# Transformer layer: two gated feed-forwards, retention and attention mixers, gated embedding

A Trainium2 kernel in Tile, and a series of changes to it. Each change is traced through the code, then its result is given.

`layer` runs a gated feed-forward, the mixers, a second gated feed-forward and a gated embedding over 256 tokens, with a normalization after each part. Activations and weight chunks are split into high and low `F32R` halves, and plain units or seven-product `Seven` units add their products into the eight PSUM banks of tag "ps". Weights, forms and columns share 46 tiles of tag "slot"; `plan`, `take` and `done` fix the order in which weight units are used, and `slots_for_weights` sets their share. Small jobs wait in the list `side`: `along(n, job)` puts a job at place `n`, and each `run_side` takes one place from the front, which decides where the job's instructions stand in the code. Tile derives the waits between engines from that order, so a read that stands before its write is not ordered behind it.

## The inputs

The reference program's inputs, by name, type and shape:

~~~text
x: float32 [1, 256, 2048]
p: float32 [1, 1, 256, 256]
positions: int32 [1, 256]
ln_g: float32 [1, 4, 2048]
ln_b: float32 [1, 4, 2048]
w_ffn1_gu: float32 [1, 2048, 11264]
w_ffn1_down: float32 [1, 5632, 2048]
w_in: float32 [1, 2048, 11776]
ret_gn_g: float32 [1, 2048]
att_sinks: float32 [1, 16]
w_ret_out: float32 [1, 2048, 2048]
w_att_out: float32 [1, 1024, 2048]
w_mix_out: float32 [1, 2048, 2048]
w_ffn2_gu: float32 [1, 2048, 11264]
w_ffn2_down: float32 [1, 5632, 2048]
w_ple_gate: float32 [1, 2048, 2048]
w_ple_proj: float32 [1, 256, 2048]
~~~

## The kernel

This version passes the check below. Parts that the changes do not touch are left out, as marked.

~~~python
from contextlib import ExitStack
import concourse.bass as bass
import concourse.tile as tile
from concourse import mybir
from concourse._compat import with_exitstack
from concourse.masks import make_identity
F32 = mybir.dt.float32
F32R = mybir.dt.float32r
I32 = mybir.dt.int32
U16 = mybir.dt.uint16
AF = mybir.ActivationFunctionType
ALU = mybir.AluOpType
PSUM = bass.MemoryType.PSUM
P = 128
S = 256
D = 2048
FF = 5632
HR, DK, DV = 8, 128, 256
HA, HKV, DH = 16, 4, 64
WINDOW = 128
ALPHA = 2.0**0.25
LN_EPS = 1e-5
GN_EPS = 1e-5
KD = D // P
KF = FF // P
HELD_MIX = 4
FRONT = 6
WARM = 19
BUSY = 12, 2
FRONT_PAIRS = 3
HELD_PAIRS = 2, 3
SLOTS = 46
SEVEN = (0, 1, 2, 3)
AHEAD = {1: (4, 5), 2: (4,), 3: (4, 5), 4: (4,), 5: (4, 5), 7: (4, 5)}
AHEAD_SLOTS = 32
LATE = {"f1": 9, "f2": 6}
SEVEN_DOWN = (6, 7, 8, 9)
DOWN = {
    "f1": ("TTPTTPPSTSTSPSTSPSPSPP", "PTSTSTSPSPSPSPSPSPPPPP"),
    "f2": ("TTPTTPSTSTSPSTSPSPSPSP", "PTSTSTSPSPSPSPSPSPPPPP"),
}
FORMS_AT = (2, 6, 10, 14)
CONVERT_AT = {0: 2, 2: 3, 3: 6, 6: 4, 8: 7, 10: 5, 11: 8, 14: 9, 16: 10}
BIG = 3.0e38
MAGIC = 12582912.0
INV_2PI = 0.15915494309189535
TWO_PI = (6.283203125, -1.7814338207244873e-05, -3.4824552130885422e-09, 2.489120021209601e-13)
@with_exitstack
def layer(ctx: ExitStack, tc: tile.TileContext, io):
    nc = tc.nc
    sync, act, dve, pool, pe = nc.sync, nc.scalar, nc.vector, nc.gpsimd, nc.tensor
    const = ctx.enter_context(tc.tile_pool(name="const", bufs=1))
    big = ctx.enter_context(tc.tile_pool(name="big", bufs=1))
    slots = ctx.enter_context(tc.tile_pool(name="slots", bufs=SLOTS))
    small = ctx.enter_context(tc.tile_pool(name="small", bufs=3))
    dram = ctx.enter_context(tc.tile_pool(name="dram", bufs=1, space=bass.MemoryType.DRAM))
    psum = ctx.enter_context(tc.tile_pool(name="psum", bufs=8, space=PSUM))
    def bank(name):
        return psum.tile([P, 512], F32, tag="ps", name=name)
    def banks(name):
        return [bank(name + str(j)) for j in range(2)]
    def slot(shape, dt, name):
        return slots.tile(shape, dt, tag="slot", name=name)
    def half(name):
        return slot([P, 2, 256], F32, name)
# ... lines 66 to 77 left out
    def split(dst_hi, dst_lo, src, lo_engine=None):
        act.copy(dst_hi, src)
        (lo_engine or dve).tensor_tensor(dst_lo, src, dst_hi, ALU.subtract)
    class Chunk:
# ... lines 82 to 90 left out
        def make_hi(self):
            self.hi, self.lo = (slot(list(self.raw.shape), F32R, w + self.name) for w in "hl")
        def make_part(self, at):
            split(self.hi[:, :, at], self.lo[:, :, at], self.raw[:, :, at])
        def begin(self):
            self.hi = slot(list(self.raw.shape), F32R, "h" + self.name)
            act.copy(self.hi, self.raw)
# ... lines 98 to 100 left out
        def transfer(self):
            self.lo = slot(list(self.raw.shape), F32R, "l" + self.name)
            act.mul(self.lo, self.raw, -1.0)
            pool.dma_start(self.lo, self.raw.bitcast(F32R), accum_op=ALU.add)
        def of(self, v, kk):
            if self.paired:
                return v.rearrange("p g (k n) -> p g k n", k=2)[:, :, kk, :]
            return v[:, kk, :]
        def shaped(self, x):
            return x.rearrange("p (g n) -> p g n", g=2) if self.paired else x
        def columns(self, kk):
            return self.of(self.hi, kk), self.of(self.lo, kk)
    class Unit:
        begun, begins, lead = False, 1, 1
    class Single(Unit):
        loads, makes, keeps, time = 1, 2, 2, 12
        def __init__(self, key):
            self.key = key
        def load(self, **how):
            self.chunk = Chunk(self.key, **how)
        def begin(self):
            self.chunk.begin()
        def make(self):
            self.chunk.end()
    class Transferred(Single):
        lead = 3
        def begin(self):
            self.chunk.transfer()
        def make(self):
            self.chunk.begin()
    class Seven(Unit):
        loads, makes, keeps, time, begins = 2, 6, 7, 21, 2
        def __init__(self, key, other):
            self.key, self.other = key, other
        def load(self):
            self.a, self.b = Chunk(self.key), Chunk(self.other)
        def begin(self):
            a, b = self.a, self.b
            a.begin()
            self.both = slot([P, 2, 512], F32R, "b" + a.name)
            self.h22, self.l22 = (a.shaped(self.both[:, e]) for e in range(2))
            act.copy(self.h22, b.of(b.raw, 1))
        def make(self):
            a, b = self.a, self.b
            nm = a.name
# ... lines 146 to 166 left out
    class Prepared(Seven):
        loads, makes, keeps, time = 6, 3, 7, 21
        def load(self):
# ... lines 170 to 173 left out
            for w, v in zip(("hu", "lu", "hv", "lv"), put_by_sums.pop(self.key)):
                t = slot([P, 2, 512], F32R, w + self.a.name)
                sync.dma_start(t.bitcast(F32), v)
                self.sums.append(t)
        def begin(self):
            a = self.a
            a.begin()
            self.both = slot([P, 2, 512], F32R, "b" + a.name)
            self.h22, self.l22 = (a.shaped(self.both[:, e]) for e in range(2))
            act.copy(self.h22, self.b)
        def make(self):
            self.a.end()
            dve.tensor_tensor(self.l22, self.b, self.h22, ALU.subtract)
            self.parts_are(*self.sums)
    def sums_ahead(items, wait, every):
        def pause():
            for _ in range(every):
                yield
# ... lines 192 to 194 left out
        for j, (key, _) in enumerate(items):
# ... lines 196 to 201 left out
            away = [dram.tile([P, 2, 512], F32, name=f"{w}{a.name}") for w in ("hud", "lud", "hvd", "lvd")]
# ... lines 203 to 223 left out
    def fill(must=False):
        while True:
# ... lines 226 to 239 left out
            return
    def begin(u):
        u.begun = True
        u.begin()
        u.loads, u.makes = u.loads + u.begins, u.makes - u.begins
        room["used"] += u.begins
    def make_next():
# ... lines 247 to 255 left out
        ready.append(u)
    def take(key):
        if not ready:
            fill(True)
        u = ready.pop(0)
        assert u.key == key, (u.key, key)
        return u
    def done(u):
        room["used"] -= u.keeps
        fill()
    def slots_for_weights(n, ahead=45, far=90):
        room.update(slots=n, ahead=ahead, far=far)
    def quiet(on):
        room["quiet"] = on
    side = []
    lazy = []
    idle = lambda: None
    def run_side(n=1):
        for _ in range(n):
            if side:
                side.pop(0)()
        if lazy and next(lazy[0], "end") == "end":
            lazy.pop(0)
    def features_chunk(key, n_k, rhs, ps):
# ... lines 280 to 307 left out
        run_side()
    def features_out(groups, n_k, rhs, before=None):
        for c in range(n_k // 4):
            if before is not None:
# ... lines 312 to 315 left out
        def __init__(self, ap, n):
            self.ap, self.n, self.left = ap, n, n
# ... lines 318 to 327 left out
    def half_of(a, t):
        return tuple(x[:, t * P : (t + 1) * P] for x in a)
    def tokens_chunk(chunk, k0, lhs, sums, ts, kks=(0, 1)):
        for kk in kks:
            for t in ts:
                sums[t].add(half_of(lhs(k0 + kk), t), chunk.columns(kk))
    def tokens_out(key, n_k, lhs, ps, n=512, before=None):
        nk = 1024 // n
        sums = [Sum(ps[t][:, :n], n_k) for t in range(2)]
        for c in range(n_k // nk):
# ... lines 338 to 342 left out
            run_side()
    def block_units(units, keys):
        for kind, p in units:
            if kind in "PT":
                plan.extend((Transferred if kind == "T" and n else Single)(keys(n, p)) for n in range(2))
            else:
                plan.append((Seven if kind == "S" else Prepared)(keys(0, p), keys(1, p)))
    def block(name, units, keys, lhs, forms, sums, fold, before=None, extra=None):
        sevens = [p for kind, p in units if kind not in "PT"]
        if sevens:
            p1, p6, p7, q5 = (Sum(b, len(sevens)) for b in extra or seven_banks(name))
        for j, (kind, p) in enumerate(units):
            if before is not None:
                before(j)
            if kind in "PT":
                for n in range(2):
                    u = take(keys(n, p))
                    tokens_chunk(u.chunk, 2 * p, lhs, [sums[t][n] for t in range(2)], (0, 1))
                    done(u)
                    run_side()
                continue
            u = take(keys(0, p))
            a11, a12 = (half_of(lhs(2 * p + e), 0) for e in range(2))
            a22 = half_of(lhs(2 * p + 1), 1)
            f5, f6, f7, f3 = forms(p)
            q2, q3, q4 = sums[0][0], sums[0][1], sums[1][0]
            steps = [
                (p1, a11, u.b11), (q2, a12, u.b21), (q3, f3, u.b22), (q5, f5, u.t1),
                (p7, f7, u.t3), (p6, f6, u.t2), (q4, a22, u.t4),
            ]
            if p == sevens[-1]:
                steps = [steps[j] for j in (0, 3, 5, 4, 1, 2, 6)]
            for to, left, right in steps:
                to.add(left, right)
            done(u)
            run_side()
            if p == sevens[-1]:
                fold(p1.ap, p6.ap, p7.ap, q5.ap)
    def seven_banks(name):
        return [bank(f"{name}s{j}") for j in range(4)]
    def seven_forms(full, hi, lo):
        a11, a21 = (full[:, 0::2, t * P : (t + 1) * P] for t in range(2))
        a12, a22 = (full[:, 1::2, t * P : (t + 1) * P] for t in range(2))
        raw = slot([P, 8, P], F32, "sums")
        f5, f6, f7, f3 = (raw[:, 2 * j : 2 * j + 2, :] for j in range(4))
        dve.tensor_tensor(f5, a21, a22, ALU.subtract)
        dve.tensor_tensor(f7, a11, a21, ALU.subtract)
        dve.tensor_tensor(f6, f5, a11, ALU.subtract)
        dve.tensor_tensor(f3, a12, f6, ALU.add)
        act.copy(hi, raw)
        along(0, lambda: dve.tensor_tensor(lo, raw, hi, ALU.subtract))
        return lambda e: [(hi[:, 2 * j + e, :], lo[:, 2 * j + e, :]) for j in range(4)]
# ... lines 395 to 400 left out
    def forms_of(parts, name):
        hi, lo = (slot([P, 8, P], F32R, name + w) for w in "hl")
        return seven_forms(whole(parts, name + "w"), hi, lo)
    def units_of(order, sevens, ahead=()):
        sevens, ahead = list(sevens), list(ahead)
        plain = [p for p in range(KD // 2) if p not in sevens + ahead]
        of = {"S": sevens, "D": ahead, "P": plain, "T": plain}
        return [(kind, of[kind].pop(0)) for kind in order]
    def block_sums(ps, units, n_k):
        s = sum(kind == "S" for kind, p in units)
        return [[Sum(ps[t][n], n_k - (2 * s if t and n else s)) for n in range(2)] for t in range(2)]
    def seven_common(p1, p6, p7, q5):
        e, w = slot([P, 2, 512], F32, "eve"), slot([P, 2, 512], F32, "evw")
        act.copy(e[:, 0], p1)
        dve.tensor_tensor(w[:, 0], e[:, 0], p6, ALU.add)
        dve.tensor_tensor(e[:, 1], w[:, 0], p7, ALU.add)
        dve.tensor_tensor(w[:, 0], q5, w[:, 0], ALU.subtract)
        dve.tensor_tensor(w[:, 1], q5, e[:, 1], ALU.subtract)
        return e, w
    def plan_features(keys, n_k):
        for c in range(n_k // 4):
            for key in keys:
                plan.append(Single(key + (c,)))
    def plan_tokens(key, n_k, nk=2):
        for c in range(n_k // nk):
            plan.append(Single(key + (c,)))
    def paired_out(key, n_k, lhs, ps, before=None):
        sums = [Sum(ps[t], n_k) for t in range(2)]
        for c in range(n_k // 2):
# ... lines 430 to 455 left out
    def rsqrt(dst, var, n, eps):
        v = small.tile([P, 2, n], F32, tag=f"nv{n}", name="nv")
# ... lines 458 to 461 left out
        s = small.tile([P, n], I32, tag=f"ns{n}", name="ns", bufs=2)
        dve.tensor_scalar(s, v[:, 0].bitcast(I32), 1, None, ALU.logical_shift_right)
        y = small.tile([P, n], I32, tag=f"ny{n}", name="ny", bufs=2)
        dve.tensor_scalar(y, s, -1.0, float(0x5F3759DF - 2**31), ALU.mult, ALU.add)
        def square(cur, w, name):
            b = small.tile([P, n], F32, tag=f"nb{n}", name=name)
# ... lines 468 to 475 left out
        q = small.tile([P, n], F32, tag=f"nq{n}", name="nq")
        dve.scalar_tensor_tensor(q, h, 10.0 / 3.0, h, ALU.subtract, ALU.mult)
        y1 = small.tile([P, n], F32, tag=f"nc{n}", name="ncur")
# ... lines 479 to 481 left out
    def ln_vectors(i):
        out = []
        for name in ("ln_g", "ln_b"):
            for hf in range(2):
                v = slot([P, 1024], F32, f"{name}{i}_{hf}")
                sync.dma_start(
                    v, io[name][0, i : i + 1, hf * 1024 : (hf + 1) * 1024].broadcast_to([P, 1024])
                )
                out.append(v)
        return out[:2], out[2:]
    def ln_stats(stats, i, t, eps):
        mv = small.tile([P, 2], F32, tag="mv", name=f"mv{i}{t}")
        dve.bn_aggr(mv, stats.rearrange("p a b -> p (a b)"))
        rstd = small.tile([P, 1], F32, tag="rstd", name=f"rstd{i}{t}")
        rsqrt(rstd, mv[:, 1:2], 1, eps)
        return mv, rstd
    def ln_stats_by_root(stats, i, t, eps, between):
        mv = small.tile([P, 2], F32, tag="mv", name=f"mv{i}{t}")
        dve.bn_aggr(mv, stats.rearrange("p a b -> p (a b)"))
        root = small.tile([P, 1], F32, tag="nq1", name="nroot")
        act.activation(root, mv[:, 1:2], AF.Sqrt, bias=roots[eps], scale=4.0)
        v = small.tile([P, 1], F32, tag="nb1", name="nv")
        dve.tensor_scalar(v, mv[:, 1:2], eps, -4.0, ALU.add, ALU.mult)
        between(mv)
        cur = small.tile([P, 1], F32, tag="nc1", name="ncur")
        dve.reciprocal(cur, root)
        b = small.tile([P, 1], F32, tag="nh1", name="nb")
        dve.tensor_scalar(b, cur, cur, v, ALU.mult, ALU.mult)
        rstd = small.tile([P, 1], F32, tag="rstd", name=f"rstd{i}{t}")
        dve.scalar_tensor_tensor(rstd, b, 3.0, cur, ALU.add, ALU.mult)
        return mv, rstd
    def table_of(f):
        act.activation(warm, warm, f)
# ... lines 515 to 522 left out
    def ln_normal(y, t, mv, rstd, g, b, k0, nk):
        ln_center(y, t, mv, g, k0, nk)
        ln_scale(y, t, rstd, b, k0, nk)
    def ln_turn(y, t, i, new, k0, nk, keep=None):
        ps = bank(f"lnps{i}{t}{k0}").rearrange("p (a b) -> p a b", a=4)[:, :nk]
        for j in range(nk):
# ... lines 529 to 536 left out
    class Norm:
        def __init__(self, cols, sums, combine, y, stats, i, eps, keepers, away, put_off):
            self.cols, self.sums, self.combine, self.y, self.stats = cols, sums, combine, y, stats
            self.i, self.eps, self.away, self.put_off = i, eps, away, put_off
# ... lines 541 to 550 left out
        def normal(self, t):
# ... lines 552 to 560 left out
            ln_normal(self.y, t, *self.mvr[t], g, b, 2, 2)
        def more(self, t, c):
            ln_normal(self.y, t, *self.mvr[t], *self.vectors, 4 * c, 4)
        def turn(self, t, c):
            args = self.y, t, self.i, self.new
            if c < 3 and (t, c + 1) != self.put_off:
                self.more(t, c + 1)
            self.sums_behind()
            if c == 0:
                for k0 in (0, 2):
                    ln_turn(*args, k0, 2, self.keep.get(c))
            else:
                ln_turn(*args, 4 * c, 4, self.keep.get(c))
        def follow(self, n, events):
            while events and events[0][0] == n:
                what = events.pop(0)[1]
                if what == "sums":
                    self.normal(1)
                elif what == "make":
                    make_next()
                elif what == "more":
                    self.more(*self.put_off)
                elif what == "go":
                    quiet(False)
                elif what == "part":
                    self.part()
                else:
                    self.turned.append(what)
                    self.turn(*what)
        def run(self, steps, lhs, events, blks=(), calm=2):
            self.vectors = vectors.pop()
            table_of(AF.Sqrt)
            self.new = big.tile([P, KD, 512], F32R, tag="ht", name=f"ht{self.i}")
            per = len(steps) // len(self.cols)
            self.turned, events = [], list(events)
            def of_columns(t, j):
                if (j + 1) % per == 0 and (t or j + 1 < len(steps)):
                    if t:
                        self.behind.append(j // per)
                    else:
                        self.columns(t, j // per)
            held_out(steps, lhs, self.sums, of_columns, lambda: self.normal(0), lambda n: self.follow(n, events), calm)
            if blks:
                put_by(blks, lambda n: self.follow(2 * len(steps) + n, events))
            assert not events
        def part(self):
            parts = words_of(self.y[3].rearrange("p t n -> p (t n)"), f"ln{self.i}")
            along(0, lambda: self.go_over(parts))
        def go_over(self, parts):
            turns = turn_words(parts, f"ln{self.i}")
            along(2, lambda: self.join(turns))
        def join(self, turns):
            raw = slot([P, 4, S], F32, f"lnraw{self.i}")
            join_words(raw, turns)
            act.copy(self.new[:, 12:, :S], raw)
            along(0, lambda: dve.tensor_tensor(self.new[:, 12:, S:], raw, self.new[:, 12:, :S], ALU.subtract))
        def put_away(self):
            if self.away is not None:
                for c in range(4):
                    sync.dma_start(self.away[c], self.y[c])
        def first(self, steps, lhs, sums, events):
            kept, events = [], list(events)
            for j, (key, k0, n) in enumerate(steps):
                u = take(key)
                kept.append(u)
                tokens_chunk(u.chunk, k0, lhs, [sums[t][n] for t in range(2)], (0,))
                fill()
                self.follow(j + 1, events)
            for j, (key, k0, n) in enumerate(steps):
                tokens_chunk(kept[j].chunk, k0, lhs, [sums[t][n] for t in range(2)], (1,))
                done(kept[j])
                self.follow(len(steps) + j + 1, events)
            assert not events and len(set(self.turned)) == 6
            self.put_away()
            table_of(AF.Silu if self.i < 2 else AF.Sigmoid)
    def block_stats(stats, y, col):
        for t in range(2):
            dve.bn_stats(stats[:, t, col, :], y[col][:, t])
    def load_columns(src, col, name):
        v = slot([P, 2, 512], F32, f"{name}{col}")
        sync.dma_start(v, src[col])
        return v
    pp = {}
    p_raws, p_parts, vectors = [], [], []
    def load_for_norm(i):
        vectors.append(ln_vectors(i))
        if i < 2:
            p_raws.append(slot([P, 2, S], F32, "praw"))
            sync.dma_start(p_raws[0], io["pT"])
# ... lines 650 to 654 left out
    def put_by(blks, between):
# ... lines 656 to 668 left out
        for blk, ps in done_blks:
# ... lines 670 to 672 left out
            pp[blk] = dram.tile([P, 2, 512], F32, name=f"ppd{blk}")
            sync.dma_start(pp[blk], v)
    ident = const.tile([P, P], F32, name="ident")
    make_identity(nc, ident)
    cst = const.tile([P, 6], F32, name="cst")
    newton = cst[:, 4:6]
    mask = const.tile([P, 384], F32, name="mask")
    gn = const.tile([P, KD], F32, name="gn")
    sink = const.tile([P, HA], F32, name="sink")
    trig = {}
    few = const.tile([P, 3], F32, name="few")
    warm = few[:, 0:1]
    roots = {LN_EPS: few[:, 1:2], 4 * LN_EPS: few[:, 2:3]}
    ht = big.tile([P, KD, 512], F32R, tag="ht", name="xt")
# ... lines 687 to 694 left out
    rows = {i: [dram.tile([P, 2, 512], F32, name=f"y{i}{c}") for c in range(4)] for i in range(2)}
    def rotary_table(nm):
        inv, sgn = (0, 2) if nm == "r" else (1, 3)
        pos_i = slot([P, S], I32, "pos_i" + nm)
        act.dma_start(pos_i, io["positions"].broadcast_to([P, S]))
        pos = slot([P, S], F32, "pos" + nm)
        yield
        dve.tensor_copy(pos, pos_i)
        table = slot([P, 2, S], F32, "trig" + nm)
        cos, sin = trig[nm] = table[:, 0, :], table[:, 1, :]
        w = slot([P, 4, S], F32, "rot" + nm)
        ang, n, na, nb = (w[:, j, :] for j in range(4))
        dve.tensor_scalar(ang, pos, cst[:, inv : inv + 1], None, ALU.mult)
        dve.tensor_scalar(n, ang, INV_2PI, MAGIC, ALU.mult, ALU.add)
        dve.tensor_scalar(n, n, MAGIC, None, ALU.subtract)
        dve.tensor_scalar(na, n, 1.0 / 2048.0, MAGIC, ALU.mult, ALU.add)
        dve.tensor_scalar(na, na, MAGIC, 2048.0, ALU.subtract, ALU.mult)
        dve.tensor_tensor(nb, n, na, ALU.subtract)
        yield
        for who, j in ((na, 0), (nb, 0), (na, 1), (nb, 1), (na, 2), (nb, 2), (na, 3)):
            dve.scalar_tensor_tensor(ang, who, -TWO_PI[j], ang, ALU.mult, ALU.add)
            if who is nb:
                yield
        yield
        dve.tensor_scalar(n, ang, 3.1415925, -3.1415925, ALU.min, ALU.max)
        yield
        act.activation(nb, n, AF.Sin)
        yield
        dve.tensor_scalar(sin, nb, cst[:, sgn : sgn + 1], None, ALU.mult)
        dve.tensor_scalar(na, ang, 1.5707963267948966, None, ALU.add)
        dve.tensor_scalar(n, na, 3.141592653589793, -6.283185307179586, ALU.is_gt, ALU.mult)
        dve.tensor_tensor(na, na, n, ALU.add)
        dve.tensor_scalar(na, na, 3.1415925, -3.1415925, ALU.min, ALU.max)
        yield
        act.activation(cos, na, AF.Sin)
        yield
    def gu_units(name, j):
        if j == 0:
            return [("P", p) for p in range(KD // 2)]
        if name == "f2" and j in AHEAD:
            if j > 4:
                return units_of("PSDSSDSP", SEVEN, AHEAD[j])
            return units_of(*(("PPSDSDSP", SEVEN[:3]) if j % 2 else ("PPSSDSSP", SEVEN)), AHEAD[j])
        return units_of("PTSSTSST" if j >= LATE[name] else "PTSSPSST", SEVEN)
    def gu_keys(name, j):
        return lambda n, p: (name + "_gu", j, n, p)
    def down_units(name):
        n_held = HELD_PAIRS[name == "f2"]
        sevens = [2 * g + e for g in SEVEN_DOWN for e in range(2)]
        def ordered(kinds):
            seven = sevens[: kinds.count("S")]
            of = {"S": list(seven), "P": [p for p in range(KF // 2) if p not in seven]}
            of["T"] = of["P"]
            return [(kind, of[kind].pop(0)) for kind in kinds]
        first, second = (ordered(kinds) for kinds in DOWN[name])
        return first, second[:-n_held], [p for kind, p in second[-n_held:]]
    def down_keys(name, b):
        return lambda n, p: (name + "_down", 2 * b + n, p)
    def plan_ffn(name):
        for j in range(KF // 4):
            block_units(gu_units(name, j), gu_keys(name, j))
        first, second, held = down_units(name)
        block_units(first, down_keys(name, 0))
        block_units(second, down_keys(name, 1))
        plan.extend(Single(down_keys(name, 1)(n, p)) for n in range(2) for p in held)
    def along(n, job):
        while len(side) <= n:
            side.append(idle)
        at = side[n]
        side[n] = job if at is idle else lambda: (at(), job())
    def words_of(x, name):
# ... lines 766 to 771 left out
    def turn_words(parts, name):
        n = 2 * parts.shape[2] // P
        turns = slot([P, n, P], U16, name + "t")
        sync.dma_start_transpose(turns, parts.rearrange("p w n -> p (w n)"))
        return turns
    def join_words(raw, turns):
        words = raw.bitcast(U16).rearrange("p k (t n w) -> p w k t n", t=2, w=2)
        turns = turns.rearrange("p (w t k) n -> p w k t n", w=2, t=2)
        for w in range(2):
            act.copy(words[:, w], turns[:, w])
    def ffn(name, i, ht, norm, keep, residual, keepers, away):
# ... lines 783 to 787 left out
        def forms(p):
            return made[p // 2](p % 2)
# ... lines 790 to 792 left out
        def turn(j, parts):
            turns = turn_words(parts, f"{name}{j}")
            later(4, lambda: join(j, turns))
        def join(j, turns):
            raw = slot([P, 4, S], F32, f"{name}a{j}")
            raws.append(raw)
            join_words(raw, turns)
        acts = {}
        def convert(g):
            hi, lo = (slot([P, 4, S], F32R, f"{name}a{w}{g}") for w in "hl")
            act.copy(hi, raws[g])
            along(0, lambda: dve.tensor_tensor(lo, raws[g], hi, ALU.subtract))
            acts[g] = hi, lo
        for j in range(KF // 4):
# ... lines 807 to 817 left out
            if norm is not None and j == 0:
# ... lines 819 to 823 left out
                slots_for_weights(24)
            def before(u, j=j, offset=KD // 2 - len(units)):
                u += offset
                if j == 0 and norm is None and u % 2 == 0:
                    first_chunk(u // 2)
                    if u == 6:
                        slots_for_weights(24)
                    if u == 2:
                        load_constants()
                if j == 0 and u == 7:
                    for g in sorted({p // 2 for p in SEVEN}):
                        hi, lo = (slot([P, 8, P], F32R, f"{name}f{w}{g}") for w in "hl")
                        made[g] = seven_forms(keep[g], hi, lo)
                    if name == "f2":
                        g = AHEAD[1][0] // 2
                        made[g] = forms_of([ht[:, 4 * g : 4 * g + 4, :]], f"{name}f{g}")
                if name == "f2" and j in AHEAD and u == 0:
                    slots_for_weights(AHEAD_SLOTS - j)
                if j == KF // 4 - 1 and u in (4, 6):
                    convert(u // 2 - 2)
            block(f"{name}{j}", units, gu_keys(name, j), rhs, forms, sums, lambda *a: got.extend(seven_common(*a)), before, extra)
            if got:
                g, v = got
                for x, ps in ((g, pg), (v, pu)):
                    for t in range(2):
                        dve.tensor_tensor(x[:, t], x[:, t], ps[t], ALU.add)
                act.activation(g, g, AF.Silu)
                later(1, lambda g=g, v=v: dve.tensor_tensor(v, g, v, ALU.mult))
            else:
                v = slot([P, 2, 512], F32, f"{name}v{j}")
                for t in range(2):
                    act.activation(v[:, t], pg[t], AF.Silu)
                for t in range(2):
                    dve.tensor_tensor(v[:, t], v[:, t], pu[t], ALU.mult)
            later(3, lambda j=j, v=v: turned(j, v))
        stats = small.tile([P, 2, 4, 6], F32, tag="stats", name=name + "st", bufs=1)
        def others(n, ahead=45):
            slots_for_weights(SLOTS - 4 - n - (2 if lazy else 0), ahead, max(90, ahead + 12))
        lhs = lambda k: tuple(a[:, k % 4, :] for a in acts[k // 4])
        y = {}
        space = big.tile([P, 2 * len(SEVEN_DOWN), 8, P], F32R, tag="ht", name=name + "forms")
        made = {}
        first, second, held = down_units(name)
        n_of = {}
        for b, units in enumerate((first, second + [("P", p) for p in held])):
            s = sum(kind == "S" for kind, p in units)
            n_of[b] = {(t, n): KF - (2 * s if t and n else s) for t in range(2) for n in range(2)}
        def fold(b):
            def f(*a):
                e, w = seven_common(*a)
                for x, v in ((y[2 * b], e), (y[2 * b + 1], w)):
                    dve.scalar_tensor_tensor(x, x, 2.0 * ALPHA, v, ALU.mult, ALU.add)
            return f
        def before_unit(u):
            others(KF // 4 + 2 + sum(v <= u for v in CONVERT_AT) + (2 if u >= 10 else 0))
            if u in FORMS_AT:
                at = FORMS_AT.index(u)
                made[SEVEN_DOWN[at]] = seven_forms(raws[SEVEN_DOWN[at]], space[:, 2 * at], space[:, 2 * at + 1])
            if u in CONVERT_AT:
                convert(CONVERT_AT[u])
            if u in (11, 12):
                y[u - 11] = load_columns(residual, u - 11, name + "y")
        pn = [banks(f"{name}d{n}") for n in range(2)]
        sums = [[Sum(pn[n][t], n_of[0][t, n]) for n in range(2)] for t in range(2)]
        block(f"{name}d0", first, down_keys(name, 0), lhs, forms, sums, fold(0), before_unit)
        for n in range(2):
            for t in range(2):
                dve.tensor_tensor(y[n][:, t], y[n][:, t], pn[n][t], ALU.add)
        for n in range(2):
            along(8 + 4 * n, lambda n=n: block_stats(stats, y, n))
        last_ahead = 136
        last = {}
        for at, (kind, p) in enumerate(second + [("P", p) for p in held]):
            last[p // 2] = at
        def before_unit(u):
            others(2 * sum(at >= u for at in last.values()) + (4 if u < 12 else 9), 45 if u < len(second) - 5 else last_ahead)
            if u in (11, 12):
                y[u - 9] = load_columns(residual, u - 9, name + "y")
            if u == 6 and name == "f1":
                lazy.append(rotary_table("r"))
            if u == 13:
                load_for_norm(i)
            if u == len(second) - 1:
                make_for_norm()
                quiet(i < 2)
        pt_ = [banks(f"{name}e{t}") for t in range(2)]
        sums = [[Sum(pt_[t][n], n_of[1][t, n]) for n in range(2)] for t in range(2)]
        block(f"{name}d1", second, down_keys(name, 1), lhs, forms, sums, fold(1), before_unit)
        slots_for_weights(27, last_ahead, last_ahead + 24)
        steps = [(down_keys(name, 1)(n, p), 2 * p, n) for n in range(2) for p in held]
        def combine(sl, p):
            dve.tensor_tensor(sl, sl, p, ALU.add)
        norm = Norm((2, 3), sums, combine, y, stats, i, 4 * LN_EPS, keepers, away, (0, 3))
        if i < 2:
            events = ((8, (0, 0)), (10, (0, 1)), (11, (0, 2)), (12, "make"), (12, "make"), (12, "sums"))
            norm.run(steps, lhs, events, (0, 1), 4)
        else:
            norm.run(steps, lhs, ((9, (0, 0)), (11, (0, 1))))
        return norm
    def joined(ps, name, dst=None):
        lo = half(name + "lo")
        v = half(name + "v") if dst is None else dst
        for f in range(2):
            act.copy(lo[:, f], ps[f][:, S:])
            dve.tensor_tensor(v[:, f], ps[f][:, :S], lo[:, f], ALU.add)
        return v
    def rotate(ps, name, dst, cos, sin, shuffle):
# ... lines 931 to 937 left out
    SH_R = [(i + 16) % 32 for i in range(32)]
    SH_A = [i + 8 if i < 8 else i - 8 if i < 16 else i for i in range(32)]
    GATE_UNITS = units_of("PPSSPSSP", (0, 1, 2, 3))
    RET_UNITS = units_of("PPPSPSPP", (0, 1))
    VALUE_UNITS = units_of("PPSSPSSP", (0, 1, 2, 3))
# ... lines 943 to 946 left out
    def plan_mixers():
        block_units([("P", p) for p in range(KD // 2)], outer_keys)
        block_units(VALUE_UNITS, value_keys)
        for grp in range(8):
            plan_features([("w_in_f", grp)], KD)
        for grp in range(8, 16, 2):
            plan_tokens(("w_in_f2", grp), KD)
        plan_tokens(("w_av",), KD, nk=4)
        for grp in (20, 16, 17, 18, 19):
            plan_features([("w_in_f", grp)], KD)
        for grp in range(21, 29, 2):
            plan_tokens(("w_in_f2", grp), KD)
        for b in range(2):
            block_units(GATE_UNITS, gate_keys(b))
        for j in range(0, 8, 2):
            plan_tokens(("w_att2", j), KD // 2)
        for b in range(2):
            block_units(RET_UNITS, ret_keys(b))
        for blk in range(4):
            plan_tokens(("w_mix", blk), KD)
# ... lines 967 to 971 left out
    def mixers(ht, norm, residual, keepers, away):
# ... lines 973 to 990 left out
        def values(blk, ps):
            hi, lo = (slot([P, 2, 512], F32R, f"rv{w}{blk}") for w in "hl")
            if isinstance(ps, list):
                for t in range(2):
                    split(hi[:, t], lo[:, t], ps[t])
            else:
                split(hi, lo, ps)
            rv[blk] = hi, lo
# ... lines 999 to 1056 left out
        def ret2(h):
            def f():
# ... lines 1059 to 1069 left out
                st = small.tile([P, 2, 6], F32, tag="gst", name=f"gst{h}")
                mv = small.tile([P, 2, 2], F32, tag="gmv", name=f"gmv{h}")
# ... lines 1072 to 1076 left out
        def ret2b(h):
            def f():
                ps, mv = keep.pop(("m", h))
                rs = small.tile([P, 2], F32, tag="grs", name=f"grs{h}")
# ... lines 1081 to 1103 left out
        def ret3b(h, parts):
            turns = turn_words(parts, f"r{h}").rearrange("p (w h t e) n -> p h w e t n", w=2, h=2, t=2)
            raw = slot([P, 2, 2, S], F32, f"rraw{h}")
            def join(e):
                words = raw[:, e].bitcast(U16).rearrange("p e (t n w) -> p w e t n", t=2, w=2)
                for w in range(2):
                    act.copy(words[:, w], turns[:, e, w])
# ... lines 1111 to 1160 left out
        def att1(m):
            def f():
# ... lines 1163 to 1170 left out
                mx = small.tile([P, 2, 2], F32, tag="amx", name=f"amx{m}")
# ... lines 1172 to 1178 left out
                nm = small.tile([P, 2, 2], F32, tag="anm", name=f"anm{m}")
                dve.tensor_scalar(nm, mx, -1.0, None, ALU.mult)
                es = small.tile([P, 2, 2], F32, tag="aes", name=f"aes{m}")
# ... lines 1182 to 1184 left out
        def att1b(m):
            def f():
                s, nm, es = keep["a", m]
                act.activation(es, es, AF.Exp)
                sm = small.tile([P, 2, 2], F32, tag="asm", name=f"asm{m}")
# ... lines 1190 to 1214 left out
            def f():
                keep["t", m] = turn_words(keep.pop(("w", m)), f"a{m}")
# ... lines 1217 to 1255 left out
        for j in range(4):
            if j == 3:
                slots_for_weights(18)
            def before(c, j=j):
                if c == 0 and j >= 2:
                    g = j - 2
                    made[g] = forms_of([ht[:, 4 * g : 4 * g + 4, :]], f"gaf{g}")
# ... lines 1263 to 1322 left out
        stats = small.tile([P, 2, 4, 6], F32, tag="stats", name="mixst", bufs=1)
        def combine(sl, p):
            dve.scalar_tensor_tensor(sl, sl, ALPHA, p, ALU.mult, ALU.add)
# ... lines 1326 to 1328 left out
        for blk in range(3):
# ... lines 1330 to 1334 left out
            for t in range(2):
                dve.scalar_tensor_tensor(y[blk][:, t], y[blk][:, t], ALPHA, ps[t], ALU.mult, ALU.add)
            block_stats(stats, y, blk)
        y[3] = load_columns(residual, 3, "mixy")
        ps = banks("mo3")
        sums = [[Sum(ps[t], KD)] for t in range(2)]
        make_for_norm()
        first = KD // 2 - HELD_MIX
        slots_for_weights(26, 112, 160)
        for c in range(first):
            u = take(("w_mix", 3, c))
            tokens_chunk(u.chunk, 2 * c, lhs, [sums[t][0] for t in range(2)], (0, 1))
            done(u)
            run_side()
        steps = [(("w_mix", 3, c), 2 * c, 0) for c in range(first, KD // 2)]
        norm = Norm((3,), sums, combine, y, stats, 1, LN_EPS, keepers, away, (0, 2))
        norm.run(steps, lhs, ((8, (0, 0)), (10, (0, 1)), (10, "sums"), (11, "make"), (12, "make")), (2, 3), 4)
        return norm
    def embedding(ht, norm, y):
        stats = small.tile([P, 2, 4, 6], F32, tag="stats", name="plst", bufs=1)
        def finish(blk, ps, sg, t, pieces=1):
            sl = y[blk][:, t]
            n = 512 // pieces
            for at in (slice(j * n, j * n + n) for j in range(pieces)):
                act.activation(sg[:, t, at], ps[:, at], AF.Sigmoid)
            for at in (slice(j * n, j * n + n) for j in range(pieces)):
                dve.tensor_tensor(sg[:, t, at], sg[:, t, at], pp[blk][:, t, at], ALU.mult)
            dve.scalar_tensor_tensor(sl, sl, ALPHA, sg[:, t], ALU.mult, ALU.add)
            dve.bn_stats(stats[:, t, blk, :], sl)
        def first_half(mv, rstd):
            for c in range(4):
# ... lines 1366 to 1386 left out
        def last_half():
# ... lines 1388 to 1407 left out
            st = small.tile([96, P], F32R, tag="plnst", bufs=1, name="plnst")
            act.copy(st, pt[:96, :P])
            last, at = y[3][:, 1], slice(512, 1024)
            out = io["out"][0, P : 2 * P]
            dve.scalar_tensor_tensor(last, last, mv[:, 0:1], g[1][:, at], ALU.subtract, ALU.mult)
            dve.tensor_tensor(st[64:96], pt[64:96, :P], st[64:96], ALU.subtract)
            for blk in range(3):
                pe.matmul(ps[blk], st[:66], vectors_by_row[blk], start=False, stop=True)
# ... lines 1416 to 1420 left out
                sl = y[blk][:, 1]
                if blk != 1:
                    act.mul(sl, ps[blk], rstd)
                else:
                    dve.tensor_scalar(sl, ps[blk], rstd, None, ALU.mult)
                sync.dma_start(out[:, blk * 512 : blk * 512 + 512], sl)
        lhs = lambda k: (ht[:, k, :S], ht[:, k, S:])
        for j in range(4):
            pp[j] = load_columns(pp, j, "ppr")
        pair = [banks(f"pg{blk}") for blk in range(2)]
        sums = [[Sum(pair[n][t], KD) for n in range(2)] for t in range(2)]
        steps = [(("w_pg", n, p), 2 * p, n) for p in range(FRONT_PAIRS) for n in range(2)]
        norm.first(steps, lhs, sums, (
            (1, (0, 2)), (1, "sums"), (5, (1, 0)), (6, (1, 1)), (7, (1, 2)), (7, "more"), (8, "part"), (10, "go"),
        ))
        slots_for_weights(24)
        for p in range(FRONT_PAIRS, KD // 2):
            for n in range(2):
                u = take(("w_pg", n, p))
                tokens_chunk(u.chunk, 2 * p, lhs, [sums[t][n] for t in range(2)], (0, 1))
                done(u)
                run_side()
        sgs = [slot([P, 2, 512], F32, f"sg{blk}") for blk in range(2)]
        for at, (blk, t) in enumerate(((0, 0), (1, 0), (0, 1), (1, 1))):
            along(at, lambda blk=blk, t=t: finish(blk, pair[blk][t], sgs[blk], t))
        run_side()
        g, b = ln_vectors(3)
        two_rows = small.tile([P, 96], F32, tag="plnm", bufs=1, name="plnm")
        pool.memset(two_rows, 0.0)
        ident_r = small.tile([P, P], F32R, tag="identr", bufs=1, name="identr")
        act.copy(ident_r, ident)
        along(4, rows_of_vectors)
        along(5, lambda: scale(0))
        along(7, lambda: scale(1))
        for blk in range(2, 4):
            pgs = banks(f"pg{blk}")
            sums = [Sum(b, KD) for b in pgs]
            sg = slot([P, 2, 512], F32, f"sg{blk}")
            key = ("w_pg", blk)
            if blk < 3:
                for c in range(KD // 2):
                    u = take(key + (c,))
                    tokens_chunk(u.chunk, 2 * c, lhs, sums, (0, 1))
                    done(u)
                    run_side()
                finish(blk, pgs[0], sg, 0)
# ... lines 1467 to 1506 left out
    def split_x(c, at):
        to = ht[:, 4 * c : 4 * c + 4, :][:, at]
        split(to[:, :, :S], to[:, :, S:], x_parts[c][:, at])
    def warm_up():
        ps = bank("warm")
        for _ in range(WARM):
            pe.transpose(ps[:, :P], ident, ident)
    with tc.manual_schedule():
        dve.memset(warm, 0.0)
        for eps, v in roots.items():
            dve.memset(v, 4.0 * eps)
        act.activation(warm, warm, AF.Silu)
        plan_ffn("f1")
        plan.extend(Single(("w_pp", blk, 0)) for blk in range(2))
        plan_mixers()
        plan.extend(Single(("w_pp", blk, 0)) for blk in range(2, 4))
        plan_ffn("f2")
        block_units([("P", p) for p in range(KD // 2)], lambda n, p: ("w_pg", n, p))
        for blk in range(2, 4):
            plan_tokens(("w_pg", blk), KD)
        kept = sorted({p // 2 for p in SEVEN})
        warm_up()
        norm = ffn("f1", 0, ht, None, x_parts, x_columns, (), rows[0])
        norm = mixers(norm.new, norm, rows[0], kept, rows[1])
        norm = ffn("f2", 2, norm.new, norm, norm.keep, rows[1], (), None)
        embedding(norm.new, norm, norm.y)
        assert not (plan or loaded or ready or side or lazy) and not room["used"]
def kernel(**inputs):
    import numpy as np
    import concourse.bacc as bacc
    from concourse.bass_utils import run_bass_kernel_spmd
    a = {k: np.asarray(v) for k, v in inputs.items()}
    put = np.ascontiguousarray
    def by_columns(w, n_k):
# ... lines 1541 to 1609 left out
    io = {
        k[3:]: nc.dram_tensor(k, v.shape, mybir.dt.from_np(v.dtype), kind="ExternalInput").ap()
        for k, v in arrays.items()
    }
    io["out"] = nc.dram_tensor("out_h", (1, S, D), F32, kind="ExternalOutput").ap()
# ... lines 1615 to 1619 left out
~~~

## The check

Each version is built for the chip and then run in the instruction-level simulator with its race detector on. The run must end, and the outputs must be finite and agree with the reference within bounds. A version can fail by a data race (a PSUM bank conflict among them), a semaphore race, a deadlock, NaN or inf, wrong values, a read of memory that it has not written, or a refusal by the build. The simulator fills memory that was never written with NaN and refuses most reads of bytes that still belong to an earlier tile. Tile gives a tile its slot at its first write; tiles of one tag take their slots in the order in which the code first writes them, while other ready work may be reordered; a deadlock over slots is found when the kernel is built.

## Change 1, to the kernel above

~~~diff
--- before.py
+++ after.py
@@ -608,9 +608,11 @@
             along(0, lambda: self.go_over(parts))
         def go_over(self, parts):
             turns = turn_words(parts, f"ln{self.i}")
-            along(2, lambda: self.join(turns))
+            along(1 if self.i == 2 else 2, lambda: self.join(turns))
         def join(self, turns):
             raw = slot([P, 4, S], F32, f"lnraw{self.i}")
+            if self.i == 2:
+                self.keep[3] = raw
             join_words(raw, turns)
             act.copy(self.new[:, 12:, :S], raw)
             along(0, lambda: dve.tensor_tensor(self.new[:, 12:, S:], raw, self.new[:, 12:, :S], ALU.subtract))
@@ -1350,6 +1352,12 @@
         norm = Norm((3,), sums, combine, y, stats, 1, LN_EPS, keepers, away, (0, 2))
         norm.run(steps, lhs, ((8, (0, 0)), (10, (0, 1)), (10, "sums"), (11, "make"), (12, "make")), (2, 3), 4)
         return norm
+    EMBED_UNITS = units_of("TTTTSSTS", (4, 5, 6))
+    embed_keys = lambda n, p: ("w_pg", n, p)
+    def plan_embedding():
+        block_units(EMBED_UNITS, embed_keys)
+        for blk in range(2, 4):
+            plan.extend((Transferred if c % 2 else Single)(("w_pg", blk, c)) for c in range(KD // 2))
     def embedding(ht, norm, y):
         stats = small.tile([P, 2, 4, 6], F32, tag="stats", name="plst", bufs=1)
         def finish(blk, ps, sg, t, pieces=1):
@@ -1427,22 +1435,32 @@
         lhs = lambda k: (ht[:, k, :S], ht[:, k, S:])
         for j in range(4):
             pp[j] = load_columns(pp, j, "ppr")
-        pair = [banks(f"pg{blk}") for blk in range(2)]
-        sums = [[Sum(pair[n][t], KD) for n in range(2)] for t in range(2)]
+        pair = [banks(f"pg{t}") for t in range(2)]
+        sums = block_sums(pair, EMBED_UNITS, KD)
         steps = [(("w_pg", n, p), 2 * p, n) for p in range(FRONT_PAIRS) for n in range(2)]
         norm.first(steps, lhs, sums, (
             (1, (0, 2)), (1, "sums"), (5, (1, 0)), (6, (1, 1)), (7, (1, 2)), (7, "more"), (8, "part"), (10, "go"),
         ))
+        slots_for_weights(20)
+        made, got = {}, []
+        def make_forms(c):
+            hi, lo = (slot([P, 8, P], F32R, f"pgf{w}{c}") for w in "hl")
+            made[c] = seven_forms(norm.keep.pop(c), hi, lo)
+        def before(u):
+            if EMBED_UNITS[FRONT_PAIRS + u][1] == 7:
+                make_forms(3)
+        make_forms(2)
+        block(
+            "pg", EMBED_UNITS[FRONT_PAIRS:], embed_keys, lhs, lambda p: made[p // 2](p % 2), sums,
+            lambda *a: got.extend(seven_common(*a)), before,
+        )
+        made.clear()
         slots_for_weights(24)
-        for p in range(FRONT_PAIRS, KD // 2):
-            for n in range(2):
-                u = take(("w_pg", n, p))
-                tokens_chunk(u.chunk, 2 * p, lhs, [sums[t][n] for t in range(2)], (0, 1))
-                done(u)
-                run_side()
-        sgs = [slot([P, 2, 512], F32, f"sg{blk}") for blk in range(2)]
-        for at, (blk, t) in enumerate(((0, 0), (1, 0), (0, 1), (1, 1))):
-            along(at, lambda blk=blk, t=t: finish(blk, pair[blk][t], sgs[blk], t))
+        def gated(n, t):
+            dve.tensor_tensor(got[n][:, t], got[n][:, t], pair[t][n], ALU.add)
+            finish(n, got[n][:, t], got[n], t)
+        for at, (n, t) in enumerate(((0, 0), (1, 0), (0, 1), (1, 1))):
+            along(at, lambda n=n, t=t: gated(n, t))
         run_side()
         g, b = ln_vectors(3)
         two_rows = small.tile([P, 96], F32, tag="plnm", bufs=1, name="plnm")
@@ -1521,14 +1539,12 @@
         plan_mixers()
         plan.extend(Single(("w_pp", blk, 0)) for blk in range(2, 4))
         plan_ffn("f2")
-        block_units([("P", p) for p in range(KD // 2)], lambda n, p: ("w_pg", n, p))
-        for blk in range(2, 4):
-            plan_tokens(("w_pg", blk), KD)
+        plan_embedding()
         kept = sorted({p // 2 for p in SEVEN})
         warm_up()
         norm = ffn("f1", 0, ht, None, x_parts, x_columns, (), rows[0])
         norm = mixers(norm.new, norm, rows[0], kept, rows[1])
-        norm = ffn("f2", 2, norm.new, norm, norm.keep, rows[1], (), None)
+        norm = ffn("f2", 2, norm.new, norm, norm.keep, rows[1], (2,), None)
         embedding(norm.new, norm, norm.y)
         assert not (plan or loaded or ready or side or lazy) and not room["used"]
 def kernel(**inputs):
~~~

The first two column blocks of `embedding` now use seven-product units for pairs 4 to 6, with forms from kept `norm.keep` chunks and some transferred weights elsewhere. Two things are to be checked: whether `join` has filled `keep[3]` and both halves of `self.new[:, 12:]` before `make_forms(3)` and pair 7 read them, and whether the kept chunks, forms and weights fit in the `slot` tiles without a deadlock.

`units_of("TTTTSSTS", (4, 5, 6))` gives T0 T1 T2 T3 S4 S5 T7 S6, and `block` takes the last five. Event 8 of `first` puts `go_over` at `side[0]`. `block` calls `run_side` after each `n` of a T unit and once after an S unit: calls 1 and 2 in T3, 3 after S4, 4 after S5, 5 and 6 in T7. Call 1 runs `go_over`, and `along(1, ...)` puts `join` at call 3, which sets `keep[3]` and writes the high half. Its `along(0, ...)` puts the low half at call 4. `make_forms(3)` and the products of T7 stand after call 4, and the low tile of `made[3]` is written at call 5, before S6.

There are 46 `slot` tiles. In `first`, 27 for weights, `y` 4, `pp` 4, norm vectors 4, `keep[2]` 1 and words 1 make 41. The vectors end at event 7. In the block, `y` 4, `pp` 4, `keep[2]` 1, forms 6, words and turns 2, `raw` 1 and `seven_common` 2 make 20 even if all are live. Weights may still hold 27 when their share drops to 20, but until S4 is done at most 14 of these are live, which makes 41. T3 and S4 give back 2, 2 and 7, so after S4 weights hold at most 20, which makes 40, and every first write finds a slot.

Verdict: it passes the check.

Result: the version passed the check.

## Change 2, on top of change 1

~~~diff
--- before.py
+++ after.py
@@ -608,7 +608,7 @@
             along(0, lambda: self.go_over(parts))
         def go_over(self, parts):
             turns = turn_words(parts, f"ln{self.i}")
-            along(1 if self.i == 2 else 2, lambda: self.join(turns))
+            along(2, lambda: self.join(turns))
         def join(self, turns):
             raw = slot([P, 4, S], F32, f"lnraw{self.i}")
             if self.i == 2:
~~~

The job `join` is queued two places ahead in `side` for every norm, where the last norm had used one place. Two things are to be checked: whether `keep[3]` is set before `make_forms(3)` takes it, and whether the subtraction into `self.new[:, 12:, S:]` is issued before the products of pair 7 read that half.

`block` runs T3, S4, S5, T7, S6, with `run_side` calls 1 and 2 in T3, 3 after S4, 4 after S5, 5 and 6 in T7. `part` has left `go_over` at `side[0]`, so call 1 runs it. Its `along(2, ...)` leaves calls 2 and 3 idle and puts `join` at call 4. That call stores `self.keep[3] = raw` and issues `join_words`. `before` for T7 comes next, so `make_forms(3)` takes a tile that is set and written.

At call 4 `join` also issues the copy into `self.new[:, 12:, :S]`, but only queues the subtraction at `side[0]`, which is call 5. For T7 with `n` 0, `block` issues `tokens_chunk` with `2 * p` = 14 first and calls `run_side` after `done(u)`. `lhs` hands over `ht[:, k, S:]` for k 14 and 15, and the subtraction that fills this half stands behind those products.

That tensor is `ht2`. It has tag "ht" in `big` with `bufs=1`, the place `f2forms` held before. The products of pair 7 read low-half bytes that `ht2` has not written and that still belong to `f2forms`.

Verdict: it reads memory that it has not written, or goes out of bounds.

Result: the version read memory that it had not written, or went out of bounds.

~~~text
RuntimeError: Attempt to read data for sbuf tensor ht2_18943 (id: 3725) accessed memory that's potentially conflicting with
  - f2forms_17119 (line 866, id: 3339)
~~~

## Change 3, on top of change 1

~~~diff
--- before.py
+++ after.py
@@ -1447,7 +1447,7 @@
             hi, lo = (slot([P, 8, P], F32R, f"pgf{w}{c}") for w in "hl")
             made[c] = seven_forms(norm.keep.pop(c), hi, lo)
         def before(u):
-            if EMBED_UNITS[FRONT_PAIRS + u][1] == 7:
+            if EMBED_UNITS[FRONT_PAIRS + u][1] == 6:
                 make_forms(3)
         make_forms(2)
         block(
~~~

The forms of chunk 3 are now made just before the unit for pair 6 instead of before the unit for pair 7. Two things are to be checked: whether the `raw` tile in `keep[3]` keeps its slot until `seven_forms` has read it, and whether the `lo` tile of `made[3]`, written by a job in `side`, is written before the products of pair 6 read it.

`join` runs at `run_side` call 3, after S4. It writes `raw` and stores it as `keep[3]`. Its readers are the copy to the high half, the subtraction at call 4, and the instructions of `seven_forms` that take `norm.keep.pop(3)`. The tile's release depends on all its accessors, so the slot stays with `raw` until the four `dve.tensor_tensor` lines have read it. This place holds.

The units are T3, S4, S5, T7, S6, so pair 6 is at `u` = 4, the last one. Calls 1 to 6 are over when `before(4)` runs `make_forms(3)`. `seven_forms` issues `act.copy(hi, raw)` at once, but `along(0, ...)` leaves the subtraction into `lo` for call 7. In an S unit `run_side` is called after all seven `to.add(left, right)` and `done(u)`.

As `p == sevens[-1]`, the steps are reordered to (0, 3, 5, 4, 1, 2, 6), and the second, `q5` with `f5`, already takes the low part of `made[3]`. That tile, `pgfl3`, has had no write yet, so S6 reads bytes that belong to an earlier tile of tag "slot".

Verdict: it reads memory that it has not written, or goes out of bounds.

Result: the version read memory that it had not written, or went out of bounds.

~~~text
RuntimeError: Attempt to read data for sbuf tensor pgfl3_19443 (id: 3806) accessed memory that's potentially conflicting with
  - hvw_pg_0_5_19257 (line 63, id: 3772)
~~~

## Change 4, to the kernel above

~~~diff
--- before.py
+++ after.py
@@ -35,12 +35,6 @@
 AHEAD_SLOTS = 32
 LATE = {"f1": 9, "f2": 6}
 SEVEN_DOWN = (6, 7, 8, 9)
-DOWN = {
-    "f1": ("TTPTTPPSTSTSPSTSPSPSPP", "PTSTSTSPSPSPSPSPSPPPPP"),
-    "f2": ("TTPTTPSTSTSPSTSPSPSPSP", "PTSTSTSPSPSPSPSPSPPPPP"),
-}
-FORMS_AT = (2, 6, 10, 14)
-CONVERT_AT = {0: 2, 2: 3, 3: 6, 6: 4, 8: 7, 10: 5, 11: 8, 14: 9, 16: 10}
 BIG = 3.0e38
 MAGIC = 12582912.0
 INV_2PI = 0.15915494309189535
@@ -608,12 +602,12 @@
             along(0, lambda: self.go_over(parts))
         def go_over(self, parts):
             turns = turn_words(parts, f"ln{self.i}")
-            along(2, lambda: self.join(turns))
+            along(3, lambda: self.join(turns))
         def join(self, turns):
             raw = slot([P, 4, S], F32, f"lnraw{self.i}")
             join_words(raw, turns)
             act.copy(self.new[:, 12:, :S], raw)
-            along(0, lambda: dve.tensor_tensor(self.new[:, 12:, S:], raw, self.new[:, 12:, :S], ALU.subtract))
+            along(1, lambda: dve.tensor_tensor(self.new[:, 12:, S:], raw, self.new[:, 12:, :S], ALU.subtract))
         def put_away(self):
             if self.away is not None:
                 for c in range(4):
@@ -738,22 +732,31 @@
         return units_of("PTSSTSST" if j >= LATE[name] else "PTSSPSST", SEVEN)
     def gu_keys(name, j):
         return lambda n, p: (name + "_gu", j, n, p)
-    def down_units(name):
-        n_held = HELD_PAIRS[name == "f2"]
-        sevens = [2 * g + e for g in SEVEN_DOWN for e in range(2)]
-        def ordered(kinds):
-            seven = sevens[: kinds.count("S")]
-            of = {"S": list(seven), "P": [p for p in range(KF // 2) if p not in seven]}
-            of["T"] = of["P"]
-            return [(kind, of[kind].pop(0)) for kind in kinds]
-        first, second = (ordered(kinds) for kinds in DOWN[name])
-        return first, second[:-n_held], [p for kind, p in second[-n_held:]]
+    def down_units(n_held):
+        first = [("P", p) for p in range(2 * SEVEN_DOWN[0])]
+        g = SEVEN_DOWN[0]
+        sevens = [2 * h for h in SEVEN_DOWN[:3]] + [2 * SEVEN_DOWN[2] + 1, 2 * SEVEN_DOWN[3]]
+        plain = [p for p in range(2 * g, KF // 2) if p not in sevens]
+        plain = [p for p in plain if p < 2 * SEVEN_DOWN[2]] + sorted(
+            (p for p in plain if p >= 2 * SEVEN_DOWN[2]), key=lambda p: p < 2 * SEVEN_DOWN[3] + 2
+        )
+        while sevens or plain:
+            for kind, of in (("S", sevens), ("P", plain)):
+                if of:
+                    first.append((kind, of.pop(0)))
+        plain = [p for p in range(KF // 2) if p // 2 not in SEVEN_DOWN]
+        second = [("P", p) for p in plain[:2]]
+        rest = plain[2:]
+        for g in SEVEN_DOWN:
+            for e in range(2):
+                second += [("S", 2 * g + e), ("P", rest.pop(0))]
+        return first, second + [("P", p) for p in rest[:-n_held]], rest[-n_held:]
     def down_keys(name, b):
         return lambda n, p: (name + "_down", 2 * b + n, p)
     def plan_ffn(name):
         for j in range(KF // 4):
             block_units(gu_units(name, j), gu_keys(name, j))
-        first, second, held = down_units(name)
+        first, second, held = down_units(HELD_PAIRS[name == "f2"])
         block_units(first, down_keys(name, 0))
         block_units(second, down_keys(name, 1))
         plan.extend(Single(down_keys(name, 1)(n, p)) for n in range(2) for p in held)
@@ -863,7 +866,7 @@
         y = {}
         space = big.tile([P, 2 * len(SEVEN_DOWN), 8, P], F32R, tag="ht", name=name + "forms")
         made = {}
-        first, second, held = down_units(name)
+        first, second, held = down_units(HELD_PAIRS[name == "f2"])
         n_of = {}
         for b, units in enumerate((first, second + [("P", p) for p in held])):
             s = sum(kind == "S" for kind, p in units)
@@ -875,12 +878,16 @@
                     dve.scalar_tensor_tensor(x, x, 2.0 * ALPHA, v, ALU.mult, ALU.add)
             return f
         def before_unit(u):
-            others(KF // 4 + 2 + sum(v <= u for v in CONVERT_AT) + (2 if u >= 10 else 0))
-            if u in FORMS_AT:
-                at = FORMS_AT.index(u)
-                made[SEVEN_DOWN[at]] = seven_forms(raws[SEVEN_DOWN[at]], space[:, 2 * at], space[:, 2 * at + 1])
-            if u in CONVERT_AT:
-                convert(CONVERT_AT[u])
+            if u == 0 and name == "f1":
+                lazy.append(rotary_table("r"))
+            g = u // 2 + 2
+            others(2 * KF // 4 - max(0, KF // 4 - 1 - g) + (2 if u >= 10 else 0))
+            if u % 2 == 0:
+                if 2 <= u < 2 + 2 * len(SEVEN_DOWN):
+                    at = u // 2 - 1
+                    made[SEVEN_DOWN[at]] = seven_forms(raws[SEVEN_DOWN[at]], space[:, 2 * at], space[:, 2 * at + 1])
+                if g < KF // 4:
+                    convert(g)
             if u in (11, 12):
                 y[u - 11] = load_columns(residual, u - 11, name + "y")
         pn = [banks(f"{name}d{n}") for n in range(2)]
@@ -890,7 +897,7 @@
             for t in range(2):
                 dve.tensor_tensor(y[n][:, t], y[n][:, t], pn[n][t], ALU.add)
         for n in range(2):
-            along(8 + 4 * n, lambda n=n: block_stats(stats, y, n))
+            block_stats(stats, y, n)
         last_ahead = 136
         last = {}
         for at, (kind, p) in enumerate(second + [("P", p) for p in held]):
@@ -899,8 +906,6 @@
             others(2 * sum(at >= u for at in last.values()) + (4 if u < 12 else 9), 45 if u < len(second) - 5 else last_ahead)
             if u in (11, 12):
                 y[u - 9] = load_columns(residual, u - 9, name + "y")
-            if u == 6 and name == "f1":
-                lazy.append(rotary_table("r"))
             if u == 13:
                 load_for_norm(i)
             if u == len(second) - 1:
~~~

The down projection's unit order is computed in `down_units` instead of read from `DOWN`, with conversions, rotary table, column statistics and the norm's `join` retimed. Two things are to be checked: whether each `acts` and `made` entry is complete before the unit that reads it, and whether `self.new[:, 12:, S:]` is written before pair 6 of `embedding` reads it.

`first` is P0 to P11, then S12 P13 S14 P15 S16 P20 S17 P21 S18 P19. `made[6]` to `made[9]` are begun at `u` 2, 4, 6 and 8, with low tiles one `run_side` later, and S12 is at `u` = 12. `convert(g)` runs at `u` = 2g - 4. The tightest is `convert(10)` at 16: its low tile is issued by the `run_side` that ends S16, before P20 at 17. These entries are complete in time.

`go_over` runs at the first `run_side` after `Norm.first`. `along(3, ...)` puts `join` at the fifth, and `along(1, ...)` puts the low half at the seventh. The embedding goes on with pair 3 and calls `run_side` after each `n`, so pair 6 with `n` 0 is multiplied after the sixth call and before the seventh. It reads `ht[:, 12, S:]` unwritten.

These delays stand in `Norm` for every `self.i`, and `plan_mixers` opens with the same eight P pairs. So the fault is met first on `ht0`: with `bufs=1` for tag "ht", its unwritten low half still belongs to `f1forms`.

Verdict: it reads memory that it has not written, or goes out of bounds.

Result: the version read memory that it had not written, or went out of bounds.

~~~text
RuntimeError: Attempt to read data for sbuf tensor ht0_5937 (id: 1201) accessed memory that's potentially conflicting with
  - f1forms_4095 (line 867, id: 823)
~~~
